# A change to a kernel

A Trainium2 kernel in raw Bass. Each change is traced through the code before it is run; then its result is given, and at the end why.

## The inputs

From the reference program:

~~~python
D_MODEL = 1024
BATCH = 1
SEQ = 256
DEPTH = 2
N_EVEN = (DEPTH + 1) // 2
N_ODD = DEPTH // 2
A_HEADS = 8
A_HEAD_DIM = 64
A_WIDTH = A_HEADS * A_HEAD_DIM
MOBA_BLOCK = 256
MOBA_TOPK = 3
Q_CHUNK = 64
ROPE_THETA = 10000.0
B_HEADS = 8
B_HEAD_K = 32
B_HEAD_V = 64
B_KEY_WIDTH = B_HEADS * B_HEAD_K
B_VAL_WIDTH = B_HEADS * B_HEAD_V
GLA_GATE_RANK = 16
GLA_GATE_NORM = 16.0
GLA_CHUNK = 64
MIX_WIDTH = A_WIDTH + B_VAL_WIDTH
EVEN_PROJ = 3 * A_WIDTH + 2 * B_KEY_WIDTH + B_VAL_WIDTH + GLA_GATE_RANK + B_VAL_WIDTH
EVEN_SPLITS = (
    A_WIDTH,
    2 * A_WIDTH,
    3 * A_WIDTH,
    3 * A_WIDTH + B_KEY_WIDTH,
    3 * A_WIDTH + 2 * B_KEY_WIDTH,
    3 * A_WIDTH + 2 * B_KEY_WIDTH + B_VAL_WIDTH,
    3 * A_WIDTH + 2 * B_KEY_WIDTH + B_VAL_WIDTH + GLA_GATE_RANK,
)
D_RNN = D_MODEL
RG_BLOCKS = 4
RG_BLOCK_W = D_RNN // RG_BLOCKS
RG_CONV = 4
LRU_C = 8.0
D_FF = 3 * D_MODEL
FFN_CONV = 3
NORM_EPS = 1e-6
NEG_INF = -1e30
_first_inputs = first_inputs
CHUNK = 64
def setup_inputs(seed=0):
    out = dict(first_inputs(seed))
    for name, value in second_inputs(seed + 1).items():
        if name != "x":
            out[name + "_2"] = value
    return out
def setup_inputs(seed=0):
    import zlib
    import numpy as np
    out = dict(_drawn_inputs(seed))
    spreads = {}
    factors = {'ffn_norm_g': 4.688,
     'od_b_a': 200.0,
     'od_b_x': 200.0,
     'ffn1_pre_2': 3.134,
     'ffn1_post_2': 4.589,
     'b_gate_2': 35.186,
     'b_pool_group_2': 8.0,
     'pool_scale_2': 10.591,
     'ffn2_pre_2': 3.468,
     'ffn2_post_2': 5.11,
     'od_conv_b': 49.92,
     'od_w_a': 39.024,
     'od_w_x': 24.424,
     'od_lambda': 35.2,
     'mix_post_2': 2.769,
     'od_w_in': 8.0,
     'od_conv_w': 8.0,
     'od_w_out': 8.0}
    for name, (base, spread) in spreads.items():
        noise = np.random.default_rng([zlib.crc32(name.encode()), seed]).standard_normal(out[name].shape)
        drawn = base * np.exp(spread * noise) if base else spread * noise
        out[name] = __import__('jax').numpy.asarray(drawn.astype(out[name].dtype))
    for name, factor in factors.items():
        out[name] = (out[name] * factor).astype(out[name].dtype)
    return out
~~~

## The kernel

This version passes the check below. Parts that the changes do not touch are left out, as marked.

~~~python
from contextlib import ExitStack
import numpy as np
import concourse.bass as bass
from concourse import mybir
from concourse.alu_op_type import AluOpType as ALU
F32 = mybir.dt.float32
F32R = mybir.dt.float32r
U32 = mybir.dt.uint32
ACT = mybir.ActivationFunctionType
AX_X = mybir.AxisListType.X
P = 128
T = 256
# ... lines 13 to 18 left out
BLOCKS = 16
RING = 4
RAWS = 3
LAYERS2 = 2
LEVELS = 8
# ... lines 24 to 33 left out
C0, E0 = {}, {}
_c = _e = 0
for _name, _nc, _ne in FIRST:
    C0[_name], E0[_name] = _c, _e
# ... lines 38 to 40 left out
    C0[_name], E0[_name] = _c, _e
    _c, _e = _c + _nc, _e + _ne
LAYER_CHUNKS = _c - FIRST_CHUNKS
LAYER_EVENTS = sum(n for _, _, n in LAYER)
BANKS = 4
SPLIT, AXBANKS = 5, (4, 5, 6, 7)
# ... lines 47 to 51 left out
PAR1 = {}
# ... lines 53 to 56 left out
    PAR1[_name] = _at
# ... lines 58 to 66 left out
SCR = 48
Q_, K_, V_, BQ, BK, BV, BOG, GK = 0, 4, 8, 12, 14, 16, 20, 24
WGK, COS, SIN, PERM, ROT = 25, 26, 27, 28, 30
PROB, VT, MBMASK, LVMASK = 26, 38, 42, 44
PT, MBUF, EBUF, QD, OB = 0, 0, 4, 8, 8
PRE, ACC, GEL, HID, HB = 0, 8, 16, 20, 24
YA, PIN, GA, GP, PRE2, ACC2, UU, INV = 0, 8, 16, 24, 32, 38, 41, 44
WIN, DIFF = 16, 20
# ... lines 75 to 86 left out
    def after(self, name, layer=0):
        n = self.names.index(name) + 1
        return self.sem, n + layer * len(self.names)
    def did(self, name):
        assert self.names[self.at % len(self.names)] == name, (self.names[self.at % len(self.names)], name)
        self.at += 1
        return self.sem, 1
# ... lines 94 to 96 left out
    def after(self, name, layer=0):
        return self.sem, self.names.index(name) + 1 + layer * len(self.names)
    def one(self):
        return self.sem, 1
class Chunk:
    def __init__(self, phase, n, layer=0):
        self.n, self.buf, self.phase, self.layer = n, n % 3, phase, layer
        self.number = C0[phase] + n + layer * LAYER_CHUNKS
        self.slot = self.number % RING
        self.wide = phase in WIDE and n >= NARROW
        self.event = E0[phase] + n + layer * LAYER_EVENTS + (n - NARROW if self.wide else 0)
        self.bank = self.event % BANKS
        self.last = self.event + 1 if self.wide else self.event
def chunks(phase, count, layer=0, done=0):
    return [Chunk(phase, n, layer) for n in range(done, count)]
def program(nc, x_in, stream, par1_in, par2_in, ev_const, mask_const, mats, inv_in, out):
    with ExitStack() as ctx:
# ... lines 114 to 118 left out
        w_hi = sb("w_hi", [P, RING, BLOCKS * P], F32R)
        w_lo = sb("w_lo", [P, RING, BLOCKS * P], F32R)
        x = sb("x_resid", [P, KT, T])
        xs = sb("x_split", [P, KT, 2, T], F32R)
        hs = sb("h_split", [P, FF1, 2, T], F32R)
        scr = sb("scratch", [P, SCR, T])
# ... lines 125 to 129 left out
        par1 = sb("params1", [P, NPAR1])
        par2all = sb("params2", [P, LAYERS2, NPAR2])
        small = sb("small", [P, 88])
        ps = ctx.enter_context(nc.psum_tensor("psum", [P, 8, 512], F32))
        IDENT, ONES, HEADONES = mat[:, 0, :], mat[:, 1, :], mat[:, 2, :]
        eps = small[:, 0:1]
        RINV = ps[:, 6, 0:T]
# ... lines 137 to 141 left out
        def S(a, n=1):
            return scr[:, a:a + n, :]
        def S1(a):
            return scr[:, a, :]
        landed = [sem(f"chunk_landed_{s}") for s in range(RAWS)]
        hi_ready = sem("chunk_hi_ready")
        lo_ready = sem("chunk_lo_ready")
        chunk_done = sem("chunk_multiplied")
        pair_taken = sem("psum_pair_taken")
# ... lines 151 to 164 left out
        def rest_chunk(dve, n):
            if n < CHUNKS:
                dve.wait_ge(hi_ready, n + 1)
                dve.tensor_tensor(w_lo[:, n % RING, :], raw[:, n % RAWS, :], w_hi[:, n % RING, :].bitcast(F32),
                                  ALU.subtract).then_inc(lo_ready, 1)
        def refill_lo(dve, c):
            rest_chunk(dve, c.number + RING - 1)
        def tile(bank_, m):
            return ps[:, bank_, m * T:(m + 1) * T]
        def multiply(pe, c, tiles_, src, k0, nk, first, last, ready=None, blk0=0, signal=None, hooks={}):
            for k in range(nk):
                if ready is not None:
                    pe.wait_ge(*ready(k0 + k))
                for m, dst in enumerate(tiles_):
# ... lines 179 to 182 left out
                    done = pe.matmul(dst, w_lo[:, c.slot, b:b + P], src[:, k0 + k, 0, :], start=False,
# ... lines 184 to 188 left out
        def multiply_wide(pe, c, banks, src, k0, nk, first, last, ready=None, hooks={}):
            for k in range(nk):
                if ready is not None:
                    pe.wait_ge(*ready(k0 + k))
                for m, bank_ in enumerate(banks):
# ... lines 194 to 197 left out
                    done = pe.matmul(tile(bank_, 0), w_lo[:, c.slot, b:b + P], src[:, k0 + k, 0, :],
# ... lines 199 to 204 left out
        def alternating(pe, first, second, src, nk, hi, lo, k0=0):
            both = (first, second)
# ... lines 207 to 217 left out
            for k in range(nk):
                pe.wait_ge(*lo(k0 + k))
                for c in both:
                    for m in range(2):
                        b = (k * 2 + m) * P
                        done = pe.matmul(tile(c.bank, m), w_hi[:, c.slot, b:b + P], src[:, k0 + k, 1, :],
# ... lines 224 to 226 left out
        def bank(pair, tiles=2):
            return ps[:, pair, 0:tiles * T].rearrange("p (m t) -> p m t", m=tiles)
        def take_scaled(dve, c, dst, tiles=2):
# ... lines 230 to 249 left out
        def sums_pe(pe, squares, opens, closes):
            for n, part in enumerate(squares):
                for h in range(2):
                    ins = pe.matmul(ps[:, 7, h:h + 1], part[:, h * P:(h + 1) * P], ONES[:, 0:1],
# ... lines 254 to 272 left out
        def residual_pool(pool, tr, l, gain=None):
# ... lines 274 to 291 left out
        def rinv_pe(pe, tr, l):
            pe.wait_ge(*tr["stat"].after("inverse", l))
            for h in range(2):
                ins = pe.matmul(RINV[:, h * P:(h + 1) * P], small[:, 4 + h:5 + h].to_broadcast([P, P]), IDENT,
# ... lines 296 to 306 left out
        def pre_pe(pe, phases, tr, summed, l, mean=lambda: None, mean_at=0):
            for ph, n in phases:
                done = 0
                if ph == phases[0][0]:
# ... lines 311 to 316 left out
                    done = 3
                whole_pe(pe, ph, n, l, done)
        def whole_pe(pe, ph, n, l, done=0):
# ... lines 320 to 348 left out
        def post_dve(dve, tr, gain, nxt, ngain, l, next_layer, last, resid):
# ... lines 350 to 362 left out
            for g in range(1, KT // 2):
# ... lines 364 to 366 left out
                first = S(HB, 2) if g == 1 else sqacc[:, :, :]
# ... lines 368 to 373 left out
        def final_act(act, tr, gain):
            for k in range(KT):
                ins = act.activation(S1(HB + k), x[:, k, :], ACT.Square, scale=gain[:, k:k + 1])
                if k % 2:
                    ins.then_inc(*tr["sq"].one())
# ... lines 379 to 390 left out
        def last_dve(dve, gain, resid):
# ... lines 392 to 395 left out
            for ks in ((0,), (1,), (2, 3), (4, 5), (6, 7)):
                k, n = ks[0], len(ks)
                for j in ks:
                    dve.scalar_tensor_tensor(out=S1(HB + j), in0=S1(HB + j), scalar=gain[:, j:j + 1],
# ... lines 400 to 403 left out
        def out_tracks(name, layered, post):
            n = 1 if layered else 0
            counts = {"sq": 3 if post else 4, "acc": 4}
            tr = {k: Signal(sem(f"{name}_{k}"), n * counts[k]) for k in ("sq", "acc")}
            tr["half"] = Signal(halves_taken, 12 * n, 6 * HALF_STAGES.index(name) if name in HALF_STAGES else 0)
            for k, s_ in last_tiles.items():
                if post or k.startswith("tile6"):
# ... lines 411 to 413 left out
        def groups(phase, per, layer):
            for g in range(4):
                cs = [Chunk(phase, g * per + q, layer) for q in range(per)]
                e = E0[phase] + g * (2 if per > 1 else 1) + layer * LAYER_EVENTS
                yield g, cs, e % BANKS, e
        def out_pe(pe, phase, per, src, nk, hi, lo, l, k0=0, tr=None, post=None, done=2):
            if per == 1 and done == 2:
                alternating(pe, Chunk(phase, 0, l), Chunk(phase, 1, l), src, nk, hi, lo, k0)
            for g, cs, pair, event in groups(phase, per, l):
                if per == 1 and g < done:
                    continue
                if per > 1 and g < 3:
                    pe.wait_ge(pair_taken, event + 2)
                    for q, c in enumerate(cs):
                        pe.wait_ge(lo_ready, c.number + 1)
                        multiply_wide(pe, c, (pair, (pair + 1) % BANKS), src, 8 * q, min(8, nk - 8 * q),
                                      q == 0, q == per - 1, lo)
                    continue
                pe.wait_ge(pair_taken, event + 1)
                apart = tr is not None and g == 3
                both = [tile(pair, 0), tile(SPLIT, 0)] if apart else pair_tiles(pair)
                for q, c in enumerate(cs):
# ... lines 436 to 447 stand in the diff
                              start=bool(first) and k == 0, stop=False)
                    pe.matmul(dst, w_hi[:, c.slot, b:b + P], src[:, k0 + k, 1, :], start=False, stop=False)
                    done = pe.matmul(dst, w_lo[:, c.slot, b:b + P], src[:, k0 + k, 0, :], start=False,
                                     stop=k == nk - 1)
                done.then_inc(*(tr["tile6_done"].one() if m == 0 else (chunk_done, 1)))
            if post is not None:
                pe.wait_ge(*tr["acc"].count(4, l))
                if post is PN["last"]:
                    sums_pe(pe, (sqacc[:, 0, :],), True, False)
                    pe.wait_ge(*tr["sq7"].count(1, l))
                    sums_pe(pe, (sqb[:, 1, :],), False, True).then_inc(*post["stat"].one())
                    rinv_pe(pe, post, 0)
                    return
                mean_of(pe, sqacc[:, 0, :], True, False)
                pe.wait_ge(*tr["sq7"].count(1, l))
                mean_of(pe, sqb[:, 1, :], False, True).then_inc(*post["stat"].one())
                awake_pe(pe, src, AWAKE)
        def awake_pe(pe, src, n):
            for k in range(n):
                pe.matmul(ps[:, 7, :], src[:, k, 0, 0:P], src[:, k, :, :].rearrange("p a t -> p (a t)"),
# ... lines 468 to 472 left out
        def out_act(act, phase, per, tr, dst, l, nxt=None, gain=None):
            if nxt is None:
                act.activation(small[:, 6:7], eps, ACT.Sqrt)
            for g, cs, pair, event in groups(phase, per, l):
                for c in cs if g < 3 else cs[:-1]:
                    act.wait_ge(chunk_done, c.number + 1)
                    refill_hi(act, c)
                c = cs[-1]
                if g < 3:
                    act.wait_ge(*taken(event + (1 if per > 1 else 0)))
# ... lines 483 to 485 left out
                    act.activation(squares_of(g, nxt),
                                   x[:, 2 * g:2 * g + 2, :] if dst is None else S(dst + 2 * g, 2),
# ... lines 488 to 490 left out
                if nxt is not None:
                    split_hi(act, nxt, gain, 6)
                    act.wait_ge(*taken(event))
# ... lines 494 to 499 left out
                if dst is None:
                    act.wait_ge(*taken(event))
                    act.activation(sqb[:, 1, :], x[:, 7, :], ACT.Square).then_inc(*tr["sq7"].one())
                else:
                    act.wait_ge(chunk_done, c.number + 1)
                    act.activation(sqb[:, 1, :], tile(SPLIT, 0), ACT.Square).then_inc(*tr["sq7"].one())
            return c
        def out_dve(dve, phase, per, tr, dst, l, nxt=None, gain=None):
            def evict(g, n, m, src):
                k = 2 * g + m
                if dst is None:
                    xg = x[:, k:k + n, :]
                    return dve.tensor_tensor(xg, src, xg, ALU.add)
                return dve.tensor_copy(S(dst + k, n), src)
# ... lines 514 to 519 left out
            for g, cs, pair, event in groups(phase, per, l):
                for c in cs[:-1]:
                    refill_lo(dve, c)
                c = cs[-1]
                if g < 3 and per > 1:
                    dve.wait_ge(chunk_done, c.number + 1)
                    for m, bank_ in enumerate((pair, (pair + 1) % BANKS)):
                        evict(g, 1, m, bank(bank_, 1)).then_inc(*tr["half"].one())
                    for m, bank_ in enumerate((pair, (pair + 1) % BANKS)):
                        k = 2 * g + m
                        dve.wait_ge(*tr["half"].count(2 * g + m + 1, l))
                        to = x[:, k:k + 1, :] if dst is None else S(dst + k)
                        dve.tensor_tensor(to, tile(bank_, 1).unsqueeze(1), to, ALU.add).then_inc(pair_taken, 1)
                    refill_lo(dve, c)
                    if nxt is not None:
                        for t in range(2):
                            split_lo(dve, nxt, gain, g * 2 + t, l)
                    if g == 1 or g == 2 and nxt is not None:
                        sum_squares(g)
                    continue
# ... lines 540 to 546 stand in the diff
                    if g == 1 or g == 2 and nxt is not None:
                        sum_squares(g)
                    continue
                dve.wait_ge(*tr["tile6_done"].count(1, l))
                evict(3, 1, 0, bank(pair, 1)).then_inc(*tr["tile6_taken"].one())
                if nxt is None:
                    sum_squares(2)
                    fold_dve(dve, sqacc, tr["acc"].count(2, l), tr["acc"].one())
                    dve.wait_ge(*tr["sq6"].count(1, l))
# ... lines 556 to 560 left out
                dve.wait_ge(chunk_done, c.number + 1)
                if dst is not None:
                    dve.wait_ge(*tr["sq7"].count(1, l))
                evict(3, 1, 1, bank(SPLIT, 1)).then_inc(pair_taken, 1)
                if nxt is not None:
# ... lines 566 to 568 left out
                    refill_lo(dve, c)
            return c
        def summed(tr, l=0):
# ... lines 572 to 576 left out
        def wide_count(c):
            return (WIDE.index(c.phase) + 2 * c.layer) * (FF2 - NARROW) + c.n - NARROW + 1
        def scaled(c):
            if c.wide:
                return up_scaled, wide_count(c)
            return taken(c.event)
        def up_act(act, phase, n, tr, func, conv, pre, l, final=None):
            def gate(c, prev):
                s = (c.slot - prev) % RING
                act.wait_ge(*(tr["gate"].count(c.n + 1 - prev, l) if conv else scaled(Chunk(phase, c.n - prev, l))))
# ... lines 587 to 593 left out
            def taps(c):
                w, b = conv
                act.wait_ge(*taken(c.event))
# ... lines 597 to 601 left out
            for c in chunks(phase, n, l):
                at = c.n
                act.wait_ge(chunk_done, c.number + 1)
# ... lines 605 to 634 left out
        def up_dve(dve, phase, n, tr, conv, pre, l, post=None):
# ... lines 636 to 722 left out
        G4 = range(4)
# ... lines 724 to 736 left out
        O = {n: out_tracks(n, n in ("downA", "w_o", "downB"), n in POST_STAGES) for n in
             ("ev_out", "down0", "od_out", "down1", "downA", "w_o", "downB")}
        U = {"up0": up_tracks("up0", FF1, False, True), "up1": up_tracks("up1", FF1, False, True),
             "upA": up_tracks("upA", FF2, True, False), "upB": up_tracks("upB", FF2, True, False)}
        start_act = Steps(sem("start_act"), [f"sq{g}" for g in G4])
        start_dve = Steps(sem("start_dve"), ["eps"] + [f"acc{g}" for g in range(1, 4)] + ["fold"])
        L = range(1, LEVELS + 1)
        J4 = range(4)
        ev_pe = Steps(sem("ev_pe"), [f"rot{j}" for j in J4] + [f"score{j}" for j in J4] +
                      ["vT", "pTa", "z", "pTb", "pTc", "pv", "bvT"] +
                      sum(([f"lv{i}a", f"lv{i}b"] for i in range(LEVELS + 1)), []) +
                      ["gpv", "gst", "gspread"])
        exps = {j: [f"exp{j}_{i}" for i in range(4)] for j in J4}
        ev_act = Steps(sem("ev_act"), exps[0] + exps[1] + exps[2] + ["vt"] + exps[3] +
                       ["pt", "abs", "ex", "ln", "ohi", "bvt"] +
                       sum(([f"er{i}", f"el{i}"] + (["silu"] if i == 4 else []) for i in L), []) +
                       ["lam_ex", "gsq", "grms", "ghi"])
        LAMN = ["l_e", "l_s", "l_r", "l_z", "l_w"] + [f"l_p{i}" for i in range(16)] + ["l_m", "l_c0", "l_c"]
        soft = {j: [f"smask{j}", f"mx{j}_0", f"mx{j}_1", f"nmx{j}"] for j in J4}
        norm = {j: [f"rs{j}", f"pn{j}_0", f"pn{j}_1"] for j in J4}
        ev_dve = Steps(sem("ev_dve"), sum(([f"rsin{j}", f"rcos{j}", f"rope{j}"] for j in J4), []) +
                       soft[0] + soft[1] + norm[0] + soft[2] + norm[1] + soft[3] + norm[2] + ["z0", "z1"] +
                       norm[3] + ["mn", "pt", "g", "qs", "l_abs", "olo"] +
                       ["al1", "sel0a", "sel0b"] +
# ... lines 761 to 768 stand in the diff
        def conv_names(g):
            return [f"{t}{d}_{g}" for d in (1, 2, 3) for t in "ab"]
        ax_names = [[f"r{j}", f"i{j}"] for j in range(8)]
        od_act = Steps(sem("od_act"), ["a_0", "b_0", "a_1", "b_1", "hi0", "hi1", "a_2", "b_2", "hi2", "a_3", "b_3"] +
                       sum(ax_names[:2], []) + ["hi3"] + sum(ax_names[2:], []) +
                       sum(([f"a{h}", f"tanh{h}", f"a2{h}"] for h in G4), []) + [f"sqrt{h}" for h in G4] +
                       ["gelu0", "gelu1", "yhi0", "yhi1", "gelu2", "yhi2", "gelu3", "yhi3"])
        od_dve = Steps(sem("od_dve"), conv_names(0) + conv_names(1) + ["lo0", "lo1"] + conv_names(2) + ["lo2"] +
                       conv_names(3) + ["lo3"] + sum(([f"la{j}", f"ux{j}"] for j in range(8)), []) +
                       [f"v{h}" for h in G4] +
# ... lines 779 to 781 left out
        def windows():
            out_ = []
            for g in G4:
# ... lines 785 to 790 left out
        pool_act = Steps(sem("pool_act"), [f"phi{g}" for g in G4])
# ... lines 792 to 807 left out
        def rotated_pe(pe, j):
            pe.wait_ge(*taken(E0["ev_in"] + j))
            if j > 1:
                pe.wait_ge(*ev_dve.after(f"rsin{j - 2}"))
            for t in range(2):
                ins = pe.matmul(ps[:, 6 + j % 2, t * T:(t + 1) * T], scr[:, PERM, 0:P], S1(Q_ + 2 * j + t),
                                start=True, stop=True)
            ins.then_inc(*ev_pe.did(f"rot{j}"))
        def scores_pe(pe, j):
            pe.wait_ge(*ev_dve.after(f"smask{j - 1}" if j else "rope3"))
            for h in (2 * j, 2 * j + 1):
# ... lines 819 to 821 left out
                ins = pe.matmul(ps[:, 6 + h % 2, P:3 * P], q[:, P:T], k, start=True, stop=True)
            ins.then_inc(*ev_pe.did(f"score{j}"))
        def attention_pe(pe):
            def transposed(src, name):
# ... lines 826 to 829 left out
                ins_.then_inc(*ev_pe.did(name))
            prob = S(PROB, 12).rearrange("p a t -> p (a t)").rearrange("p (h c) -> p h c", h=HEADS)
            def probs_transposed(heads, name):
# ... lines 833 to 835 left out
                ins_.then_inc(*ev_pe.did(name))
            pe.wait_ge(*taken(E0["ev_in"] + 12))
            transposed(V_, "vT")
            pe.wait_ge(*ev_dve.after("pn1_1"))
            probs_transposed(range(0, 4), "pTa")
            pe.wait_ge(*ev_dve.after("smask3"))
            for m in range(2):
                ins = pe.matmul(ps[:, 6, m * T:(m + 1) * T], scr[0:16, WGK, m * P:(m + 1) * P],
                                scr[0:16, GK, :], start=True, stop=True)
            ins.then_inc(*ev_pe.did("z"))
            pe.wait_ge(*ev_act.after("vt"))
            pe.wait_ge(*ev_dve.after("pn2_1"))
            probs_transposed((4, 5), "pTb")
            pe.wait_ge(*ev_dve.after("pn3_1"))
            probs_transposed((6, 7), "pTc")
            pe.wait_ge(*ev_act.after("pt"))
            pe.wait_ge(*ev_dve.after("pt"))
            values_pe(pe, S(PT, 12), "pv")
            transposed(BV, "bvT")
            pe.wait_ge(*ev_act.after("ohi"))
            pe.wait_ge(*ev_dve.after("olo"))
            pe.wait_ge(*ev_act.after("bvt"))
            for half_, b0 in (("a", 0), ("b", 4)):
                pe.wait_ge(*ev_dve.after("qs"))
                for h in range(b0, b0 + 4):
                    o, t = 32 * (h % 4), h // 4
                    for b in range(2):
                        ins = pe.matmul(level0(h, b), scr[o:o + 32, BK + t, b * P:(b + 1) * P],
                                        scr[o:o + 32, BQ + t, b * P:(b + 1) * P], start=True, stop=True)
                ins.then_inc(*ev_pe.did(f"lv0{half_}"))
            attended_pe(pe, 0, 0, 2)
            for i in L:
                pe.wait_ge(*ev_dve.after(f"ml{i}"))
                pe.wait_ge(*ev_dve.after(f"sel{max(i - 2, 0)}b"))
                for t, half_ in enumerate("ab"):
                    pe.wait_ge(*ev_dve.after(f"mr{i}{half_}"))
                    q = qd(t)
                    k = scr[:, MBUF + 2 * (i % 2) + t, :]
                    if i == LEVELS:
                        ins = pe.matmul(ps[:, 6 + t, :], k[:, 0:P], q, start=True, stop=True)
                    else:
                        q = q.rearrange("p (h b x) -> p h b x", h=4, b=2)
                        for b in range(2):
                            ins = pe.matmul(level(i, t, b).rearrange("p (h x) -> p h x", h=4),
                                            k[:, b * P:(b + 1) * P], q[:, :, b, :], start=True, stop=True)
                    ins.then_inc(*ev_pe.did(f"lv{i}{half_}"))
# ... lines 882 to 889 stand in the diff
                    c = (2 * j + b) * 2
# ... lines 891 to 896 stand in the diff
                for b in range(2):
                    c = (2 * j + b) * P
# ... lines 899 to 910 stand in the diff
                multiply(pe, c, pair_tiles(c.bank), hs, 4, 4, False, True, lambda k: ev_dve.after("glo"),
                         blk0=8, signal=(chunk_done, 1))
        def values_pe(pe, weights_t, name, bank0=0):
            wt = weights_t.rearrange("p a t -> p (a t)").rearrange("p (h c) -> p h c", h=HEADS)
            vt = S(VT, 4).rearrange("p (a b) t -> p a (b t)", a=2)
            for h in range(HEADS):
                o = 64 * (h % 2)
                v0, v1 = vt[:, 0, h * 64:h * 64 + 64], vt[:, 1, h * 64:h * 64 + 64]
                pe.matmul(ps[o:o + 64, bank0 + h // 2, 0:T], v0, wt[:, h, 0:T], start=True, stop=False)
                ins = pe.matmul(ps[o:o + 64, bank0 + h // 2, P:T], v1, wt[:, h, T:T + P], start=False, stop=True)
            ins.then_inc(*ev_pe.did(name))
        def exps_act(act, j):
            prob = S(PROB, 12).rearrange("p a t -> p (a t)").rearrange("p (h c) -> p h c", h=HEADS)
            act.wait_ge(*ev_dve.after(f"nmx{j}"))
            for n, name in enumerate(exps[j]):
                i, h = n // 2, 2 * j + n % 2
                lo_, hi_ = P * i, P + 2 * P * i
                act.activation(prob[:, h, lo_:hi_], prob[:, h, lo_:hi_], ACT.Exp, scale=0.125,
                               bias=small[:, 16 + 8 * i + h:17 + 8 * i + h],
                               accum_out=small[:, 32 + 8 * i + h:33 + 8 * i + h]).then_inc(*ev_act.did(name))
        def attention_act(act):
            vt = S(VT, 4).rearrange("p (a b) t -> p a (b t)", a=2)
            act.wait_ge(*ev_pe.after("vT"))
            act.activation(vt, ps[:, 4:6, :], ACT.Copy).then_inc(*ev_act.did("vt"))
            exps_act(act, 3)
            pt = S(PT, 12).rearrange("p a t -> p (a t)").rearrange("p (h c) -> p h c", h=HEADS)
            act.wait_ge(*ev_pe.after("pTa"))
            act.activation(pt[:, 0:4, :], ps[:, 0:4, 0:3 * P], ACT.Copy).then_inc(*ev_act.did("pt"))
            act.wait_ge(*ev_dve.after("z1"))
            act.activation(sqb[:, :, :], S(GK, 2), ACT.Abs).then_inc(*ev_act.did("abs"))
            act.wait_ge(*ev_act.after("abs"))
            act.activation(sqb[:, :, :], sqb[:, :, :], ACT.Exp, scale=-1.0).then_inc(*ev_act.did("ex"))
            act.wait_ge(*ev_act.after("ex"))
            act.activation(sqb[:, :, :], sqb[:, :, :], ACT.Ln, bias=small[:, 1:2]).then_inc(*ev_act.did("ln"))
            for n in (11, 12):
                refill_hi(act, Chunk("ev_in", n))
            act.wait_ge(*ev_pe.after("pv"))
            act.activation(hs[:, 0:4, 0, :], ps[:, 0:4, 0:T], ACT.Copy).then_inc(*ev_act.did("ohi"))
            act.wait_ge(*ev_pe.after("bvT"))
            act.activation(vt, ps[:, 4:6, :], ACT.Copy).then_inc(*ev_act.did("bvt"))
            for i in L:
                n = 2 ** (i - 1)
                F = S(GK, 2).rearrange("p a (b s n) -> p (a b) s n", s=2, n=n)
                E = S(EBUF + 2 * (i % 2), 2).rearrange("p a (b s n) -> p (a b) s n", s=2, n=n)
                act.wait_ge(*ev_dve.after(f"al{i}"))
                act.activation(E[:, :, 1, :], F[:, :, 1, :], ACT.Exp).then_inc(*ev_act.did(f"er{i}"))
                act.activation(E[:, :, 0, :], E[:, :, 0, :], ACT.Exp).then_inc(*ev_act.did(f"el{i}"))
                if i == 4:
                    act.activation(S(BOG, 4), S(BOG, 4), ACT.Silu).then_inc(*ev_act.did("silu"))
            act.wait_ge(*ev_dve.after("l_abs"))
            act.activation(small[:, 56:64], small[:, 48:56], ACT.Exp, scale=-1.0).then_inc(*ev_act.did("lam_ex"))
            act.activation(small[:, 6:7], eps, ACT.Sqrt)
            act.wait_ge(*ev_pe.after("gpv"))
            act.activation(S(EBUF, 4), ps[:, 4:8, 0:T], ACT.Square).then_inc(*ev_act.did("gsq"))
            act.wait_ge(*ev_pe.after("gst"))
            act.activation(small[:, 32:48], ps[:, 0, 0:16], ACT.Sqrt, bias=eps).then_inc(*ev_act.did("grms"))
            act.wait_ge(*ev_dve.after("gm"))
            act.activation(hs[:, 4:8, 0, :], S(OB, 4), ACT.Copy).then_inc(*ev_act.did("ghi"))
        def odd_act(act):
            A = od_act
            xr = [Chunk("od_xr", g) for g in G4]
            gate0 = Chunk("od_gate0", 0)
            gate = [Chunk("od_gate", g) for g in range(3)]
            def last_tap(g):
                act.wait_ge(*taken(xr[g].event))
                for t, nm in enumerate("ab"):
                    k = 2 * g + t
                    act.activation(S1(XC + k), S1(TMP + 2 * xr[g].slot + t), ACT.Identity,
                                   scale=par1[:, PAR1["odw"] + 4 * k + 3:PAR1["odw"] + 4 * k + 4],
                                   bias=par1[:, PAR1["odb"] + k:PAR1["odb"] + k + 1]).then_inc(*A.did(f"{nm}_{g}"))
# ... lines 981 to 984 left out
            def sigmoids(j):
                q, s = divmod(j, 4)
                if s == 3:
                    act.wait_ge(chunk_done, Chunk("od_ax", q).number + 1)
                else:
                    act.wait_ge(ax_done, 3 * q + s + 1)
                for t, (dst, b, nm) in enumerate(((RR, "ba", "r"), (II, "bx", "i"))):
                    act.activation(S1(dst + j), tile(AXBANKS[j % 4], t), ACT.Sigmoid,
                                   bias=par1[:, PAR1[b] + j:PAR1[b] + j + 1]).then_inc(*A.did(f"{nm}{j}"))
            def gelu(c, g):
                act.wait_ge(*taken(c.event))
# ... lines 996 to 1001 left out
            act.wait_ge(chunk_done, xr[0].number + 1)
            rms_spread(act, N["mixnorm1"], 0)
            refill_hi(act, xr[0])
            act.wait_ge(chunk_done, xr[1].number + 1)
# ... lines 1006 to 1009 left out
            act.wait_ge(chunk_done, xr[2].number + 1)
# ... lines 1011 to 1013 left out
            act.wait_ge(chunk_done, xr[3].number + 1)
# ... lines 1015 to 1018 left out
            act.wait_ge(chunk_done, gate0.number + 1)
# ... lines 1020 to 1037 left out
            for h in G4:
                act.wait_ge(*od_dve.after(f"v{h}"))
                act.activation(S(RR + 2 * h, 2), S(RR + 2 * h, 2), ACT.Sqrt).then_inc(*A.did(f"sqrt{h}"))
            act.wait_ge(chunk_done, gate[0].number + 1)
# ... lines 1042 to 1045 left out
            act.wait_ge(chunk_done, gate[1].number + 1)
# ... lines 1047 to 1052 left out
            act.wait_ge(chunk_done, gate[2].number + 1)
            refill_hi(act, gate[2])
        def hybrid_act(act, l):
# ... lines 1056 to 1059 left out
            for g in G4:
                c = Chunk("bg", g, l)
                act.wait_ge(chunk_done, c.number + 1)
# ... lines 1063 to 1065 left out
            for g in G4:
                c = Chunk("pool_in", g, l)
                act.wait_ge(chunk_done, c.number + 1)
# ... lines 1069 to 1095 left out
            for n in range(8):
# ... lines 1097 to 1100 left out
                for t, dst in enumerate((GA, GP)):
                    act.activation(S(dst + n), S(PRE2 + 2 * c.buf + t), ACT.Sigmoid,
                                   bias=par2all[:, l, bass.ds(PAR2["bgate"] + 8 * t + n, 1)])\
# ... lines 1104 to 1135 left out
        def maxima_dve(dve, j):
# ... lines 1137 to 1143 left out
            dve.reduce_max(small[:, 16 + 2 * j:18 + 2 * j], two[:, :, 0:P], AX_X).then_inc(*ev_dve.did(f"mx{j}_0"))
            dve.reduce_max(small[:, 24 + 2 * j:26 + 2 * j], two[:, :, P:3 * P], AX_X)\
               .then_inc(*ev_dve.did(f"mx{j}_1"))
            dve.wait_ge(*ev_dve.after(f"mx{j}_1"))
            mx = small[:, 16:32].rearrange("p (i h) -> p i h", i=2)[:, :, 2 * j:2 * j + 2]
            dve.tensor_scalar(mx, mx, -0.125, None, ALU.mult).then_inc(*ev_dve.did(f"nmx{j}"))
        def normalise_dve(dve, j):
            prob = S(PROB, 12).rearrange("p a t -> p (a t)").rearrange("p (h c) -> p h c", h=HEADS)
            sums = small[:, 32:48].rearrange("p (i h) -> p i h", i=2)[:, :, 2 * j:2 * j + 2]
            dve.wait_ge(*ev_act.after(exps[j][-1]))
            dve.reciprocal(sums, sums).then_inc(*ev_dve.did(f"rs{j}"))
            dve.wait_ge(*ev_dve.after(f"rs{j}"))
            for i, (a, b) in enumerate(((0, P), (P, 3 * P))):
                two = prob[:, 2 * j:2 * j + 2, a:b]
                dve.tensor_tensor(two, two, small[:, 32 + 8 * i + 2 * j:34 + 8 * i + 2 * j].unsqueeze(2)
                                  .to_broadcast([P, 2, b - a]), ALU.mult).then_inc(*ev_dve.did(f"pn{j}_{i}"))
        def attention_dve(dve):
            V = ev_dve
            normalise_dve(dve, 2)
            dve.wait_ge(*ev_pe.after("z"))
            for m in range(2):
                dve.tensor_scalar(S1(GK + m), ps[:, 6, m * T:(m + 1) * T],
                                  par1[:, PAR1["bgk"] + m:PAR1["bgk"] + m + 1], None, ALU.add)\
                   .then_inc(*V.did(f"z{m}"))
            normalise_dve(dve, 3)
            dve.wait_ge(*ev_act.after("abs"))
            dve.tensor_scalar(S(GK, 2), S(GK, 2), 0.0, 1.0 / 16, ALU.min, ALU.mult).then_inc(*V.did("mn"))
            pt = S(PT, 12).rearrange("p a t -> p (a t)").rearrange("p (h c) -> p h c", h=HEADS)
            dve.wait_ge(*ev_pe.after("pTc"))
            dve.tensor_copy(pt[:, 4:8, :], ps[:, 4:8, 0:3 * P]).then_inc(*V.did("pt"))
            dve.wait_ge(*V.after("mn"))
            dve.wait_ge(*ev_act.after("ln"))
            dve.scalar_tensor_tensor(out=S(GK, 2), in0=sqb[:, :, :], scalar=-1.0 / 16, in1=S(GK, 2),
                                     op0=ALU.mult, op1=ALU.add).then_inc(*V.did("g"))
            dve.tensor_scalar(S(BQ, 2), S(BQ, 2), 32 ** -0.5, None, ALU.mult).then_inc(*V.did("qs"))
            lam = par1[:, PAR1["lam"]:PAR1["lam"] + 8]
            e, z, w, p, cc, ab = (small[:, a:a + 8] for a in (56, 64, 72, 16, 24, 48))
            dve.scalar_tensor_tensor(out=ab, in0=lam, scalar=-1.0, in1=lam, op0=ALU.mult, op1=ALU.max)\
               .then_inc(*V.did("l_abs"))
# ... lines 1183 to 1185 left out
            dve.wait_ge(*ev_act.after("ohi"))
            dve.tensor_tensor(hs[:, 0:4, 1, :], ps[:, 0:4, 0:T], hs[:, 0:4, 0, :].bitcast(F32), ALU.subtract)\
               .then_inc(*V.did("olo"))
            lv = S(LVMASK, 4).bitcast(U32).rearrange("p a t -> p (a t)").rearrange("p (i c) -> p i c", c=P)
            def select_half(i, half_, b0):
                dve.wait_ge(*ev_pe.after(f"lv{i}{half_}"))
                if i:
                    dve.wait_ge(*V.after(f"sel{i - 1}{half_}"))
                t = b0 // 4
                if i == LEVELS:
                    ins = dve.tensor_copy(prob[:, b0:b0 + 4, P:2 * P],
                                          ps[:, 6 + t, :].rearrange("p (h t) -> p h t", h=4))
                elif i:
                    n = 2 ** (i - 1)
                    mask = lv[:, i, :].rearrange("p (m s n) -> p m s n", s=2, n=n)[:, :, 1, :]
                    for b in range(2):
                        dst = prob[:, b0:b0 + 4, 2 * b * P:(2 * b + 1) * P]\
                            .rearrange("p h (m s n) -> p h m s n", s=2, n=n)[:, :, :, 1, :]
                        ins = dve.copy_predicated(
                            dst, mask.unsqueeze(1).to_broadcast([P, 4, P // 2 // n, n]),
                            level(i, t, b).rearrange("p (h m n) -> p h m n", h=4, n=n))
                else:
                    dst = prob[:, b0:b0 + 4, :].rearrange("p h (b t) -> p h b t", t=P)[:, :, 0:3:2, :]
                    ins = dve.copy_predicated(
                        dst, lv[:, i, :].unsqueeze(1).unsqueeze(1).to_broadcast([P, 4, 2, P]),
                        ps[:, 4:8, t * T:(t + 1) * T].rearrange("p h (b t) -> p h b t", t=P))
                ins.then_inc(*V.did(f"sel{i}{half_}"))
            def halves(ap, n):
                return ap.rearrange("p a (b s n) -> p (a b) s n", s=2, n=n)
            def boundary(i):
                n = 2 ** (i - 1)
                F, E = halves(S(GK, 2), n), halves(S(EBUF + 2 * (i % 2), 2), n)
                dve.wait_ge(*(V.after(f"f{i - 1}") if i > 1 else V.after("g")))
                if i > 2:
                    dve.wait_ge(*V.after(f"mr{i - 2}b"))
                dve.tensor_tensor(E[:, :, 0, :], F[:, :, 0, n - 1:n].to_broadcast([P, T // n, n]), F[:, :, 0, :],
                                  ALU.subtract).then_inc(*V.did(f"al{i}"))
            def right(i, t, half_):
                n = 2 ** (i - 1)
                E = S(EBUF + 2 * (i % 2) + t).rearrange("p a (m s n) -> p (a m) s n", s=2, n=n)
                dve.wait_ge(*ev_pe.after(f"lv{i - 1}{half_}"))
                ins = dve.tensor_tensor(
                    qd(t).rearrange("p (h m n) -> p h m n", h=4, n=n),
                    E[:, :, 1, :].unsqueeze(1).to_broadcast([P, 4, P // n, n]),
                    heads_apart(t).rearrange("p h (m s n) -> p h m s n", s=2, n=n)[:, :, :, 1, :], ALU.mult)
                ins.then_inc(*V.did(f"mr{i}{half_}"))
            dve.wait_ge(*ev_pe.after("pv"))
            boundary(1)
            dve.wait_ge(decay_zero, 1)
            dve.wait_ge(*ev_pe.after("lv0b"))
            select_half(0, "a", 0)
            select_half(0, "b", 4)
            for i in L:
                n = 2 ** (i - 1)
                F, E = halves(S(GK, 2), n), halves(S(EBUF + 2 * (i % 2), 2), n)
                M, K = halves(S(MBUF + 2 * (i % 2), 2), n), halves(S(BK, 2), n)
                if i > 2:
                    dve.wait_ge(*ev_pe.after(f"lv{i - 2}b"))
                dve.wait_ge(*ev_act.after(f"el{i}"))
                dve.tensor_tensor(M[:, :, 0, :], E[:, :, 0, :], K[:, :, 0, :], ALU.mult).then_inc(*V.did(f"ml{i}"))
                dve.tensor_tensor(F[:, :, 1, :], F[:, :, 1, :], F[:, :, 0, n - 1:n].to_broadcast([P, T // n, n]),
                                  ALU.add).then_inc(*V.did(f"f{i}"))
                if i < LEVELS:
                    boundary(i + 1)
                if i == 1:
                    dve.wait_ge(decay_zero, 1)
                    dve.wait_ge(apart_ready, 8)
                for t, half_ in enumerate("ab"):
                    right(i, t, half_)
                    if i > 1:
# ... lines 1256 to 1279 stand in the diff
            dve.wait_ge(*ev_act.after("lam_ex"))
            step("l_e", dve.tensor_scalar(z, e, 2.0, None, ALU.add))
            step("l_s", dve.reciprocal(z, z))
            step("l_r", dve.tensor_tensor(z, z, e, ALU.mult))
            step("l_z", dve.tensor_tensor(w, z, z, ALU.mult))
            step("l_w", dve.memset(p, 1.0 / 17))
            for i in range(8):
                step(f"l_p{2 * i}", dve.tensor_tensor(p, p, w, ALU.mult))
                step(f"l_p{2 * i + 1}", dve.tensor_scalar(p, p, 1.0 / (15 - 2 * i), None, ALU.add))
# ... lines 1289 to 1294 stand in the diff
            gate0 = Chunk("od_gate0", 0)
            gate = [Chunk("od_gate", g) for g in range(3)]
            def branch(g):
                take_scaled(dve, xr[g], S(TMP + 2 * xr[g].slot, 2))
            def conv(g):
                dve.wait_ge(*od_act.after(f"b_{g}"))
                for d in (1, 2, 3):
                    for t, nm in enumerate("ab"):
                        k = 2 * g + t
                        if d > 1:
                            dve.wait_ge(*V.after(f"{nm}{d - 1}_{g}"))
                        w = PAR1["odw"] + 4 * k + 3 - d
                        dve.scalar_tensor_tensor(out=scr[:, XC + k, d:T], in0=scr[:, TMP + 2 * xr[g].slot + t, 0:T - d],
                                                 scalar=par1[:, w:w + 1], in1=scr[:, XC + k, d:T],
                                                 op0=ALU.mult, op1=ALU.add).then_inc(*V.did(f"{nm}{d}_{g}"))
            def xr_low(g):
                dve.wait_ge(*od_act.after(f"hi{g}"))
                dve.tensor_tensor(hs[:, 8 + 2 * g:10 + 2 * g, 1, :], S(XC + 2 * g, 2),
                                  hs[:, 8 + 2 * g:10 + 2 * g, 0, :].bitcast(F32), ALU.subtract)\
                   .then_inc(*V.did(f"lo{g}"))
            refill_lo(dve, xr[0])
            inverse_spread(dve, N["mixnorm1"], 0)
            refill_lo(dve, xr[1])
# ... lines 1318 to 1324 left out
            refill_lo(dve, xr[2])
# ... lines 1326 to 1328 left out
            refill_lo(dve, xr[3])
# ... lines 1330 to 1335 left out
            def decay(j):
                dve.wait_ge(*od_act.after(f"i{j}"))
                dve.tensor_scalar(S1(RR + j), S1(RR + j), cc[:, j:j + 1], -8.0, ALU.mult, ALU.mult)\
                   .then_inc(*V.did(f"la{j}"))
                dve.tensor_tensor(S1(II + j), S1(II + j), S1(XC + j), ALU.mult).then_inc(*V.did(f"ux{j}"))
# ... lines 1341 to 1346 left out
            for h in G4:
                dve.wait_ge(*od_act.after(f"a2{h}"))
                dve.scalar_tensor_tensor(out=S(RR + 2 * h, 2), in0=S(XC + 2 * h, 2), scalar=1.0,
                                         in1=S(RR + 2 * h, 2), op0=ALU.add, op1=ALU.mult).then_inc(*V.did(f"v{h}"))
# ... lines 1351 to 1353 left out
            def scan(h):
                dve.wait_ge(*od_act.after(f"sqrt{h}"))
                dve.tensor_tensor(S(II + 2 * h, 2), S(II + 2 * h, 2), S(RR + 2 * h, 2), ALU.mult)\
                   .then_inc(*V.did(f"u{h}"))
                dve.wait_ge(*V.after(f"u{h}"))
                for k in range(2):
                    t = 2 * h + k
                    dve.tensor_tensor_scan(S1(XC + t), S1(TMP + t), S1(II + t), 0.0, ALU.mult, ALU.add)\
                       .then_inc(*V.did(f"scan{h}{k}"))
            def gated(h):
                dve.wait_ge(*od_act.after(f"gelu{h}"))
                dve.wait_ge(*V.after(f"scan{h}1"))
                dve.tensor_tensor(S(GB + 2 * h, 2), S(GB + 2 * h, 2), S(XC + 2 * h, 2), ALU.mult)\
                   .then_inc(*V.did(f"y{h}"))
            def lo(h):
                dve.wait_ge(*od_act.after(f"yhi{h}"))
                dve.tensor_tensor(hs[:, 2 * h:2 * h + 2, 1, :], S(GB + 2 * h, 2),
                                  hs[:, 2 * h:2 * h + 2, 0, :].bitcast(F32), ALU.subtract)\
                   .then_inc(*V.did(f"ylo{h}"))
# ... lines 1373 to 1388 left out
        def pool_means(pool, l):
            for g in G4:
# ... lines 1391 to 1395 left out
                pool.tensor_tensor(S(DIFF, 2), S(DIFF, 2), pair, ALU.subtract).then_inc(*pool_diff.one())
        def hybrid_dve(dve, l):
# ... lines 1398 to 1416 left out
            for g in G4:
# ... lines 1418 to 1423 left out
                src = S(PIN + 2 * g, 2)
                for s in range(g + 1):
                    d = 2 ** s
                    dst = S(WIN + 2 * (s % 2), 2)
# ... lines 1428 to 1432 left out
                    src = dst
# ... lines 1434 to 1479 left out
            for g in G4:
# ... lines 1481 to 1485 left out
                for t in range(2):
                    k = 2 * g + t
                    ins = dve.tensor_scalar(S1(PRE2 + 2 * pair + t), tile((E0["pool"] + g + l * LAYER_EVENTS) % BANKS, t),
# ... lines 1489 to 1564 left out
        def _(pe):
# ... lines 1566 to 1582 left out
            out_pe(pe, "ev_out", 1, hs, 8, None, lambda k: ev_dve.after("olo" if k < 4 else "glo"), 0, tr=O["ev_out"],
                   done=3)
# ... lines 1585 to 1603 left out
            for l in range(LAYERS2):
# ... lines 1605 to 1615 left out
                for g in G4:
                    event = E0["pool"] + g + l * LAYER_EVENTS
# ... lines 1618 to 1811 left out
def pack_params(i):
# ... lines 1813 to 1820 left out
    par1 = np.concatenate(cols, axis=1)
# ... lines 1822 to 1857 left out
def kernel(**inputs):
# ... lines 1859 to 1861 left out
    par1, par2 = pack_params(i)
# ... lines 1863 to 1876 left out
~~~

## The check

Each version is built for the chip and then run in the instruction-level simulator with its race detector on. The run must end, and the outputs must be finite and agree with the reference within bounds. A version can fail by a data race, a semaphore race, a deadlock, NaN or inf, wrong values, a read of memory that it has not written, or a refusal by the build. The simulator fills memory that was never written with NaN and refuses most reads of bytes that still belong to an earlier tile. The race detector takes semaphore waits and drains, with what follows from them, as order. Queue order serves between TensorE's matmuls and transposes, except in the row-tile case below; on another engine it does not order a compute instruction's write after an earlier compute instruction's read, whatever the distance. It also counts as data races, when nothing orders them, two engines on one PSUM bank and 32-partition quadrant, reads included; two matmuls from different row tiles of one tiling mode into one bank and quadrant; and two Pool instructions in which different Q7 cores both read or both write the same 16 partitions, the cores being counted from each operand's start partition. A wait on an engine's compute instruction covers its earlier compute instructions. Most reads of SBUF or PSUM bytes last written under another tensor's name are refused, padding included.

## Change 1, to the kernel above

~~~diff
--- before.py
+++ after.py
@@ -436,12 +436,12 @@
                     pe.wait_ge(lo_ready, c.number + 1)
                     n, last, first = min(8, nk - 8 * q), q == per - 1, ("apart" if apart else True) if q == 0 else False
                     if apart and last:
-                        tile_by_tile(pe, c, both, src, k0 + 8 * q, n, first, lo, tr, post, l)
+                        tile_by_tile(pe, c, both, src, k0 + 8 * q, n, first, lo, tr, post, l, 4 if done == 3 else 0)
                     else:
                         multiply(pe, c, both, src, k0 + 8 * q, n, first, last, lo, signal=(chunk_done, 1))
-        def tile_by_tile(pe, c, both, src, k0, nk, first, ready, tr, post, l):
+        def tile_by_tile(pe, c, both, src, k0, nk, first, ready, tr, post, l, have=0):
             for m, dst in enumerate(both):
-                for k in range(nk):
+                for k in range(have, nk):
                     pe.wait_ge(*ready(k0 + k))
                     b = (k * 2 + m) * P
                     pe.matmul(dst, w_hi[:, c.slot, b:b + P], src[:, k0 + k, 0, :],
@@ -540,7 +540,8 @@
                 if g < 3:
                     dve.wait_ge(chunk_done, c.number + 1)
                     evict(g, 2, 0, bank(pair)).then_inc(pair_taken, 1)
-                    refill_lo(dve, c)
+                    if phase != "ev_out" or g:
+                        refill_lo(dve, c)
                     if nxt is not None:
                         for t in range(2):
                             split_lo(dve, nxt, gain, g * 2 + t, l)
@@ -761,8 +762,8 @@
                        sum(([f"ml{i}", f"f{i}"] + ([f"al{i + 1}"] if i < LEVELS else []) +
                             [f"mr{i}a"] + ([f"sel{i - 1}a"] if i > 1 else []) +
                             [f"mr{i}b"] + ([f"sel{i - 1}b"] if i > 1 else []) for i in L), []) +
-                       [f"sel{LEVELS}a", f"sel{LEVELS}b"] + ["go", "gri", "gexp"] +
-                       [f"gn{j}" for j in J4] + ["gm", "glo"] + LAMN)
+                       [f"sel{LEVELS}a", f"sel{LEVELS}b"] + LAMN + ["go", "gri", "gexp"] +
+                       [f"gn{j}" for j in J4] + ["gm", "glo"])
         decay_zero = sem("decay_weights_zeroed")
         apart_zero = sem("queries_apart_zeroed")
         apart_ready = sem("queries_apart_copied")
@@ -882,8 +883,10 @@
                 if i < 7:
                     g, k0 = divmod(i + 1, 4)
                     attended_pe(pe, g, k0, 1)
+            attended_pe(pe, 2, 0, 1)
             pe.wait_ge(*ev_dve.after(f"sel{LEVELS}b"))
             values_pe(pe, S(PROB, 12), "gpv", 4)
+            attended_pe(pe, 2, 1, 1)
             pe.wait_ge(*ev_act.after("gsq"))
             for j in range(4):
                 for b in range(2):
@@ -891,6 +894,7 @@
                     ins = pe.matmul(ps[:, 0, c:c + 2], scr[:, EBUF + j, b * P:(b + 1) * P],
                                     HEADONES[:, 0:P:64], start=True, stop=True)
             ins.then_inc(*ev_pe.did("gst"))
+            attended_pe(pe, 2, 2, 1)
             pe.wait_ge(*ev_dve.after("gexp"))
             spread = S(MBUF, 4).rearrange("p a t -> p (a t)")
             for j in range(4):
@@ -899,12 +903,25 @@
                     ins = pe.matmul(ps[:, 4 + j // 2, (j % 2) * T + b * P:(j % 2) * T + (b + 1) * P],
                                     spread[:, c:c + P], IDENT, start=True, stop=True)
             ins.then_inc(*ev_pe.did("gspread"))
-            attended_pe(pe, 2, 0, 4)
+            attended_pe(pe, 2, 3, 1)
+            c = Chunk("ev_out", 3)
+            pe.wait_ge(pair_taken, c.event + 1)
+            pe.wait_ge(lo_ready, c.number + 1)
+            pe.wait_ge(*ev_act.after("grms"))
+            attended_tile_pe(pe, c, 0, tile(c.bank, 0))
+            pe.wait_ge(*ev_dve.after("gn3"))
+            attended_tile_pe(pe, c, 1, tile(SPLIT, 0))
         def attended_pe(pe, g, k0, nk):
             c = Chunk("ev_out", g)
             pe.wait_ge(pair_taken, c.event + 1)
             pe.wait_ge(lo_ready, c.number + 1)
             multiply(pe, c, pair_tiles(c.bank), hs, k0, nk, k0 == 0, False, blk0=2 * k0)
+        def attended_tile_pe(pe, c, m, dst):
+            for k in range(4):
+                b = (k * 2 + m) * P
+                pe.matmul(dst, w_hi[:, c.slot, b:b + P], hs[:, k, 0, :], start=k == 0, stop=False)
+                pe.matmul(dst, w_hi[:, c.slot, b:b + P], hs[:, k, 1, :], start=False, stop=False)
+                pe.matmul(dst, w_lo[:, c.slot, b:b + P], hs[:, k, 0, :], start=False, stop=False)
         def gated_pe(pe):
             for g in range(3):
                 c = Chunk("ev_out", g)
@@ -1256,24 +1273,6 @@
                         select_half(i - 1, half_, 4 * t)
             select_half(LEVELS, "a", 0)
             select_half(LEVELS, "b", 4)
-            dve.wait_ge(*ev_act.after("gsq"))
-            dve.tensor_copy(S(OB, 4), ps[:, 4:8, 0:T]).then_inc(*V.did("go"))
-            dve.wait_ge(*ev_act.after("grms"))
-            dve.reciprocal(small[:, 32:48], small[:, 32:48]).then_inc(*V.did("gri"))
-            dve.wait_ge(*V.after("gri"))
-            dve.tensor_copy(S(MBUF, 4).rearrange("p a t -> p (a t)").rearrange("p (c n) -> p c n", n=64),
-                            small[:, 32:48].unsqueeze(2).to_broadcast([P, 16, 64])).then_inc(*V.did("gexp"))
-            dve.wait_ge(*ev_pe.after("gspread"))
-            for j in G4:
-                g = PAR1["glag"] + j
-                dve.scalar_tensor_tensor(out=S1(OB + j), in0=S1(OB + j), scalar=par1[:, g:g + 1],
-                                         in1=ps[:, 4 + j // 2, (j % 2) * T:(j % 2 + 1) * T],
-                                         op0=ALU.mult, op1=ALU.mult).then_inc(*V.did(f"gn{j}"))
-            dve.wait_ge(*V.after("gn3"))
-            dve.tensor_tensor(S(OB, 4), S(OB, 4), S(BOG, 4), ALU.mult).then_inc(*V.did("gm"))
-            dve.wait_ge(*ev_act.after("ghi"))
-            dve.tensor_tensor(hs[:, 4:8, 1, :], S(OB, 4), hs[:, 4:8, 0, :].bitcast(F32), ALU.subtract)\
-               .then_inc(*V.did("glo"))
             def step(name, ins):
                 ins.then_inc(*V.did(name))
                 dve.wait_ge(*V.after(name))
@@ -1289,6 +1288,25 @@
             step("l_m", dve.tensor_tensor(p, p, z, ALU.mult))
             step("l_c0", dve.tensor_scalar(cc, lam, -1.0, 0.0, ALU.mult, ALU.max))
             step("l_c", dve.scalar_tensor_tensor(out=cc, in0=p, scalar=2.0, in1=cc, op0=ALU.mult, op1=ALU.add))
+            dve.wait_ge(*ev_act.after("gsq"))
+            dve.tensor_copy(S(OB, 4), ps[:, 4:8, 0:T]).then_inc(*V.did("go"))
+            dve.wait_ge(*ev_act.after("grms"))
+            dve.reciprocal(small[:, 32:48], small[:, 32:48]).then_inc(*V.did("gri"))
+            dve.wait_ge(*V.after("gri"))
+            dve.tensor_copy(S(MBUF, 4).rearrange("p a t -> p (a t)").rearrange("p (c n) -> p c n", n=64),
+                            small[:, 32:48].unsqueeze(2).to_broadcast([P, 16, 64])).then_inc(*V.did("gexp"))
+            rest_chunk(dve, C0["ev_out"] + 3)
+            dve.wait_ge(*ev_pe.after("gspread"))
+            for j in G4:
+                g = PAR1["glag"] + j
+                dve.scalar_tensor_tensor(out=S1(OB + j), in0=S1(OB + j), scalar=par1[:, g:g + 1],
+                                         in1=ps[:, 4 + j // 2, (j % 2) * T:(j % 2 + 1) * T],
+                                         op0=ALU.mult, op1=ALU.mult).then_inc(*V.did(f"gn{j}"))
+            dve.wait_ge(*V.after("gn3"))
+            dve.tensor_tensor(S(OB, 4), S(OB, 4), S(BOG, 4), ALU.mult).then_inc(*V.did("gm"))
+            dve.wait_ge(*ev_act.after("ghi"))
+            dve.tensor_tensor(hs[:, 4:8, 1, :], S(OB, 4), hs[:, 4:8, 0, :].bitcast(F32), ALU.subtract)\
+               .then_inc(*V.did("glo"))
         def odd_dve(dve):
             V = od_dve
             xr = [Chunk("od_xr", g) for g in G4]
~~~

### Trace

1. Hunks in the diff's order.
 - `out_pe` passes `have = 4 if done == 3 else 0`; `tile_by_tile` loops `range(have, nk)`. Touches the last chunk's tiles, in the pair bank and in bank 5.
 - `out_dve` skips `refill_lo` for `ev_out`, group 0. Touches `w_lo`, `lo_ready`.
 - The `ev_dve` names move `LAMN` before `go`.
 - `attention_pe` spreads `attended_pe(pe, 2, ...)` over four places and adds `attended_tile_pe` for chunk 3 of `ev_out`.
 - `attention_dve` moves the block `go` to `glo` behind the lambda steps and inserts `rest_chunk(dve, C0["ev_out"] + 3)`.

2. Skipped products in `tile_by_tile`. With `have=4` the trips are k=4..7, so `start=bool(first) and k == 0` is never true. The opening must come from `attended_tile_pe`: `start=k == 0` on its first product, k=0..3, block `b = (k * 2 + m) * P`, operands hi·hi, hi·lo, lo·hi. These are the skipped blocks and the same three products. `both = [tile(pair, 0), tile(SPLIT, 0)]` matches `tile(c.bank, 0)` and `tile(SPLIT, 0)`. The sum over k=0..7 is complete. The printed call with `done=3` is `ev_out`'s; the default is 2, which keeps `have=0`.

3. Numbers. `taken(E0["ev_in"] + 12)` and `Chunk("ev_in", 12)` point to 13 narrow `ev_in` chunks. If `ev_in` comes first, `ev_out` has numbers and events 13..16, slots 1, 2, 3, 0 and banks 1, 2, 3, 0. The use of bank 0 for `gst` while groups 0 to 2 are open agrees with this.

4. Can chunk 3's wait `pair_taken >= c.event + 1` be met before anything in `ev_out` is evicted? Event 16 reuses the bank of event 12, four events earlier. The waits of `ev_out` use the form `event + 1`, so an offset of BANKS in the count is implied. The PE has already waited `taken(E0["ev_in"] + 12)` at `vT`. No eviction of event 13 is needed.

5. Bank 0. `gst` writes `ps[:, 0, c:c + 2]`; ACT reads `ps[:, 0, 0:16]` at `grms`. The new tile 0 covers columns 0..255 of bank 0, and its first write follows `pe.wait_ge(*ev_act.after("grms"))`. That closes both the overwrite and the bank conflict. The Trainium skill's PSUM page says that an opening matmul clears the written bits of the whole bank; nothing else in bank 0 still accumulates.

6. Bank 5. `gspread` writes banks 4 and 5, and `gn2`, `gn3` read bank 5. Tile 1 waits for `gn3`, and a wait on a DVE instruction covers its earlier ones. `gsq` and `go` read banks 4..7 before `gexp`, which precedes `gspread`. Does anything use bank 5 before tile 1 is taken? `gated_pe` multiplies groups 0..2 in banks 1..3, and the waking matmuls use bank 7. No printed line between does.

7. Bank 3 earlier than before. The new `attended_pe(pe, 2, 0, 1)` runs before `sel8b` is waited for. Bank 3 last held `pv`, read by `ohi` and `olo`, both waited for by the PE before `lv0`. Do the decay levels use bank 3? `level` is left out. Level 0 is read from `ps[:, 4:8, ...]` and level 8 goes to `6 + t`. Each level from 1 on needs 4 × 256 columns, two banks, and the wait `sel{max(i - 2, 0)}b` fits two alternating pairs in 4..7. No printed line puts a level in bank 3. The other pieces at k0=1, 2, 3 accumulate in bank 3 while ACT and DVE read banks 0 and 4..7.

8. Lambda steps before `go`. DVE runs `sel8a`, `sel8b`, then waits `lam_ex`. ACT issues `lam_ex` after `el8` and `l_abs`, ahead of its wait for `gpv`, so no cycle arises. The names run `l_e ... l_c`, then `go, gri, gexp, gn0..3, gm, glo`, as the code calls them, so the assertion in `did` holds. `after("glo")` rises by the 24 names of `LAMN`, to the length of the whole list.

9. Could the small columns collide? `p` is 16:24, `cc` 24:32, `z` 64:72, `w` 72:80, `e` 56:64. `grms` and `gri` use 32:48. `cc` must now survive the GLA normalisation, which writes only 32:48 there. The bias readers of 16:32 are the `exps_act` calls, whose last result DVE awaited in `normalise_dve(dve, 3)`. Each step waits for itself, so the same-engine dependences have semaphores.

10. The early low part. `rest_chunk(dve, 16)` waits `hi_ready >= 17` and writes slot 0, last used by chunk 12. The PE is finished with chunk 12, since its tiles had been taken before `vT`. Order of `lo_ready`: 13, 14, 15 come through refills of `ev_in` 10, 11, 12; then 16 here. `out_dve` skips only `refill_lo` of chunk 13, which would have made 16 again. Group 1 then makes 17. No double increment and no gap.

11. Who raises `hi_ready` to 17? `refill_hi` is left out. If it filled chunk n + 3, chunk 16 would wait for `refill_hi(act, c)` of chunk 13 in `out_act`, behind `chunk_done` 14, which `gated_pe` signals only after `glo`; DVE would then be stuck before `glo`. If it fills n + 4, `refill_hi(act, Chunk("ev_in", 12))` in `attention_act` supplies it, long before `gsq`. A finished chunk n frees exactly the slot of n + 4, and the low part at `RING - 1` lags one chunk behind so as not to wait on ACT's same trip. A ring of four filled only three ahead would leave a free slot unused. The printed lines favour n + 4, without proving it.

12. Raw buffer for chunk 16: slot 16 % 3 = 1, previously chunk 13, whose low part is made before the PE's first `attended_pe(pe, 0, ...)`, which waits for `lo_ready` 14. The raw data of 16 therefore need no progress in `ev_out`.

13. Wait cycle between PE and DVE. DVE: `gexp`, `rest_chunk(16)`, wait `gspread`, `gn0..3`. PE: wait `gexp`, `gspread`, group 2 k=3, wait `lo_ready` 17, wait `grms`, tile 0, wait `gn3`, tile 1. `gspread` precedes the wait for 17, and `gn3` depends only on `gspread`. `ghi` needs `gm`, and `glo` needs `ghi`; neither needs tile 1. No cycle arises.

14. Operands of the new matmuls: `w_hi`, `w_lo` and `hs` are F32R, with `hs[:, 0:4]` written by `ohi` and `olo`, both awaited. N is 256, within one bank. Full 128 rows are used, so no different row tiles meet.

15. Weighing. The products are moved without loss, and banks 0 and 5 are guarded by `grms` and `gn3`. The riskiest new access is the early low part of chunk 16 against `hi_ready` 17, closed by `refill_hi` for `ev_in` 12 in `attention_act` if it fills four ahead, as the ring's size suggests. A deadlock there is the main remaining danger; bank 3 against the hidden `level` is the second. The forecast is a pass.

Verdict before the run: it passes the check (chance of passing: 81 in 100).

### Result

The version passed the check. It also gave the right result on a Trainium2 chip.

## Why change 1 passed

A near version failed with a data race:

~~~text
PsumBankConflict: PSUM bank conflict (core 0): DVE READ(psum) and the earlier PE WRITE(psum) both use PSUM bank 7, partitions 0-31, and nothing orders them: the earlier instruction is PE instruction #801 and engine DVE is only synchronized with PE instructions through #793.
Prior Instruction I-1356 :  PE Matmult out=[dt.float32@psum_set+3854:[[4096, 128], [1, 2]]] in=[dt.float32@matrices_set+256:[[384, 128], [64, 2]], dt.float32@scratch_set+1920:[[12288, 128], [1, 128]]] start_tensor_calc=True stop_tensor_calc=True tile_size=(128, 128) tile_position=(0, 0)  update:S[ev_pe]++1
[cut]
~~~

From that version to this one:

~~~diff
--- before.py
+++ after.py
@@ -884,14 +884,16 @@
                     g, k0 = divmod(i + 1, 4)
                     attended_pe(pe, g, k0, 1)
+            attended_pe(pe, 2, 0, 1)
             pe.wait_ge(*ev_dve.after(f"sel{LEVELS}b"))
             values_pe(pe, S(PROB, 12), "gpv", 4)
+            attended_pe(pe, 2, 1, 1)
             pe.wait_ge(*ev_act.after("gsq"))
             for j in range(4):
                 for b in range(2):
                     c = (2 * j + b) * 2
-                    ins = pe.matmul(ps[:, 7, T + c:T + c + 2], scr[:, EBUF + j, b * P:(b + 1) * P],
+                    ins = pe.matmul(ps[:, 0, c:c + 2], scr[:, EBUF + j, b * P:(b + 1) * P],
                                     HEADONES[:, 0:P:64], start=True, stop=True)
             ins.then_inc(*ev_pe.did("gst"))
-            attended_pe(pe, 2, 0, 4)
+            attended_pe(pe, 2, 2, 1)
             pe.wait_ge(*ev_dve.after("gexp"))
             spread = S(MBUF, 4).rearrange("p a t -> p (a t)")
@@ -902,7 +904,9 @@
                                     spread[:, c:c + P], IDENT, start=True, stop=True)
             ins.then_inc(*ev_pe.did("gspread"))
+            attended_pe(pe, 2, 3, 1)
             c = Chunk("ev_out", 3)
             pe.wait_ge(pair_taken, c.event + 1)
             pe.wait_ge(lo_ready, c.number + 1)
+            pe.wait_ge(*ev_act.after("grms"))
             attended_tile_pe(pe, c, 0, tile(c.bank, 0))
             pe.wait_ge(*ev_dve.after("gn3"))
@@ -977,5 +981,5 @@
             act.activation(S(EBUF, 4), ps[:, 4:8, 0:T], ACT.Square).then_inc(*ev_act.did("gsq"))
             act.wait_ge(*ev_pe.after("gst"))
-            act.activation(small[:, 32:48], ps[:, 7, T:T + 16], ACT.Sqrt, bias=eps).then_inc(*ev_act.did("grms"))
+            act.activation(small[:, 32:48], ps[:, 0, 0:16], ACT.Sqrt, bias=eps).then_inc(*ev_act.did("grms"))
             act.wait_ge(*ev_dve.after("gm"))
             act.activation(hs[:, 4:8, 0, :], S(OB, 4), ACT.Copy).then_inc(*ev_act.did("ghi"))
~~~

The tightest place is the GLA statistics. DVE's `go` reads `ps[:, 4:8, 0:T]`, banks 4 to 7, after waiting only for `ev_act.after("gsq")`. The PE also waits for `gsq` and then issues `gst`, so nothing orders `go` against `gst`.

The near version sent `gst` to `ps[:, 7, T + c:T + c + 2]`. The message's offset 3854 is 7·512 + 256 + 14, the last product, with c = 14. The DVE is ordered only through #793, and the eight `gst` products end at #801. The reader is likely `go`. The columns differ, 256 to 271 against 0 to 255, but the Trainium skill's PSUM page and the check go by bank and quadrant.

Here `gst` writes `ps[:, 0, c:c + 2]`, outside the banks that `go` reads. The price is that tile 0 of chunk 3 shares bank 0 with ACT's read `ps[:, 0, 0:16]`. `pe.wait_ge(*ev_act.after("grms"))`, absent from the near version, orders that, and `pe.wait_ge(*ev_dve.after("gn3"))` guards bank 5. Leaving out the `grms` wait with `gst` in bank 0 is not run.

The trace in hindsight. Steps 5 and 6 hold: `grms` guards bank 0 and `gn3` guards bank 5. No step asked whether `go` and `gst`, both released by `gsq`, could meet in one bank; the pass depends on `gst` staying in bank 0, which step 3 used only to confirm the numbering.

Step 3's numbering, step 7's `level` and step 11's refill depth rested on left-out lines. The pass shows no bank 3 conflict and no deadlock over `hi_ready` in that run; it does not print the refill depth.

To carry over. When small matmul results are placed beside other data in PSUM, list every engine that the same semaphore releases and check that none still reads that bank, disjoint columns included; then guard the new bank's next writer against the results' reader.
